# A change to a kernel

A Trainium2 kernel in raw Bass for eight cores. Each change is traced through the code before it is run; then its result is given, and at the end why.

## The inputs

From the reference program:

~~~python
D_MODEL = 2048
BATCH = 16
SEQ = 256
DEPTH = 1
DEC_BATCH = 8
DEC_SEQ = 1024
PAST_LEN = 512
GRID_W = 64
N_HEADS = 16
N_KV_HEADS = 4
HEAD_DIM = 128
ROPE_THETA = 10000.0
Q_BLOCK = 128
N_RET_HEADS = 8
RET_KEY_DIM = 128
RET_VAL_DIM = 256
RET_CHUNK = 128
D_FF = ((8 * D_MODEL // 3 + 255) // 256) * 256
EPS = 1e-6
ATTN_Q = N_HEADS * HEAD_DIM
ATTN_KV = N_KV_HEADS * HEAD_DIM
RET_QK = N_RET_HEADS * RET_KEY_DIM
RET_V = N_RET_HEADS * RET_VAL_DIM
IN_SPLITS = (ATTN_Q, ATTN_KV, ATTN_KV, RET_QK, RET_QK, RET_V, RET_V, D_MODEL, D_MODEL)
IN_OFFSETS = tuple(sum(IN_SPLITS[:i + 1]) for i in range(len(IN_SPLITS) - 1))
N_IN = sum(IN_SPLITS)
kernel_name = 'hybrid_gqa_retention_prefix_dit_step'
def setup_inputs(seed: int = 0) -> dict:
    key = jax.random.key(seed)
    ks = jax.random.split(key, 32)
    f32 = jnp.float32
    def nrm(k, shape, scale):
        return jax.random.normal(k, shape, f32) * scale
    base_decay = jnp.log(2.0 ** (5.0 + jnp.arange(N_RET_HEADS, dtype=f32)) - 1.0)
    return {
        'x_prompt': nrm(ks[0], (BATCH, SEQ, D_MODEL), 1.0),
        'x_sample': nrm(ks[1], (DEC_BATCH, DEC_SEQ, D_MODEL), 1.0),
        'cache_attn_k': nrm(ks[2], (DEC_BATCH, DEPTH, PAST_LEN, N_KV_HEADS, HEAD_DIM), 1.0),
        'cache_attn_v': nrm(ks[3], (DEC_BATCH, DEPTH, PAST_LEN, N_KV_HEADS, HEAD_DIM), 1.0),
        'state_ret_fwd': nrm(ks[4], (DEC_BATCH, DEPTH, N_RET_HEADS, RET_KEY_DIM, RET_VAL_DIM), 0.5),
        'state_ret_bwd': nrm(ks[5], (DEC_BATCH, DEPTH, N_RET_HEADS, RET_KEY_DIM, RET_VAL_DIM), 0.5),
        'c': nrm(ks[6], (DEC_BATCH, D_MODEL), 1.0),
        'c_ctx': nrm(ks[7], (D_MODEL,), 1.0),
        'norm_attn': 1.0 + nrm(ks[8], (DEPTH, D_MODEL), 0.01),
        'norm_ffn': 1.0 + nrm(ks[9], (DEPTH, D_MODEL), 0.01),
        'w_mod': nrm(ks[10], (DEPTH, D_MODEL, 6 * D_MODEL), 0.5 * D_MODEL ** -0.5),
        'b_mod': nrm(ks[11], (DEPTH, 6 * D_MODEL), 0.01),
        'w_in': nrm(ks[12], (DEPTH, D_MODEL, N_IN), D_MODEL ** -0.5),
        'q_norm': 1.0 + nrm(ks[13], (DEPTH, HEAD_DIM), 0.01),
        'k_norm': 1.0 + nrm(ks[14], (DEPTH, HEAD_DIM), 0.01),
        'ret_decay_fwd': base_decay[None, :] + nrm(ks[15], (DEPTH, N_RET_HEADS), 0.01),
        'ret_decay_bwd': base_decay[None, :] + nrm(ks[16], (DEPTH, N_RET_HEADS), 0.01),
        'ret_norm': 1.0 + nrm(ks[17], (DEPTH, RET_V), 0.01),
        'w_branch_attn': nrm(ks[18], (DEPTH, ATTN_Q, D_MODEL), ATTN_Q ** -0.5),
        'w_branch_ret': nrm(ks[19], (DEPTH, RET_V, D_MODEL), RET_V ** -0.5),
        'w_out': nrm(ks[20], (DEPTH, D_MODEL, D_MODEL), D_MODEL ** -0.5),
        'w_ffn_gate': nrm(ks[21], (DEPTH, D_MODEL, D_FF), D_MODEL ** -0.5),
        'w_ffn_up': nrm(ks[22], (DEPTH, D_MODEL, D_FF), D_MODEL ** -0.5),
        'w_ffn_down': nrm(ks[23], (DEPTH, D_FF, D_MODEL), D_FF ** -0.5),
        'final_norm': 1.0 + nrm(ks[24], (D_MODEL,), 0.01),
    }
~~~

## The kernel

This version passes the check below. Parts that the changes do not touch are left out, as marked.

~~~python
import math
from contextlib import ExitStack
import numpy as np
import concourse.bass as bass
import concourse.mybir as mybir
from concourse.bass_utils import run_bass_kernel_spmd
F32 = mybir.dt.float32
BF16 = mybir.dt.bfloat16
I32 = mybir.dt.int32
AF = mybir.ActivationFunctionType
ALU = mybir.AluOpType
AX = mybir.AxisListType
D = 2048
DFF = 5632
EPS = 1e-6
NTOK = 1536
NT = 12
# ... lines 18 to 20 left out
TB_DF, TB_MF, TB_DB, TB_MB, TB_I2, TB_XF, TB_XB, NTB = 0, 128, 256, 384, 512, 640, 768, 896
# ... lines 22 to 27 left out
    "w_in": _w_in_tiles(),
# ... lines 29 to 35 left out
def win_idx(c0):
    if c0 < 3072:
        return 2 * (c0 // 512)
    return 12 + (c0 - 3072) // 256
# ... lines 40 to 56 left out
class Buf:
    __slots__ = ("last_w", "readers", "excl", "by_eng")
    def __init__(self, excl=False):
        self.last_w = None
        self.readers = []
        self.excl = excl
        self.by_eng = {}
# ... lines 64 to 82 left out
class Kern:
# ... lines 84 to 132 left out
    def inherit(self, new, old):
        last = {}
        dmas = []
        for b in old:
            for o in ([b.last_w] if b.last_w is not None else []) + b.readers:
                if o.is_dma:
                    if o not in dmas:
                        dmas.append(o)
                elif o.eng not in last or last[o.eng].idx < o.idx:
                    last[o.eng] = o
        rs = list(last.values()) + dmas
        for b in new:
            b.readers = b.readers + rs
# ... lines 146 to 199 left out
def build():
    nc = bass.Bass("TRN2", target_bir_lowering=False)
    def din(name, shape):
        return nc.dram_tensor(name, list(shape), F32, kind="ExternalInput").ap()
    def dout(name, shape):
        return nc.dram_tensor(name, list(shape), F32, kind="ExternalOutput").ap()
# ... lines 206 to 212 left out
    rtab_d = din("rtab", [128, NTB])
# ... lines 214 to 221 left out
    def wt(nm, idx):
        (_, nk, _, nc_) = TILES[nm][idx]
        o = woffs[nm][idx]
        return wflat[nm][o:o + 128 * nk * nc_].rearrange("(p e) -> p e", p=128)
# ... lines 226 to 231 left out
    ors_d = nc.dram_tensor("ors", [16, 128, NTOK], BF16, kind="Internal").ap()
    grow_d = nc.dram_tensor("grow", [4, D], F32, kind="Internal").ap()
    x1s_d = nc.dram_tensor("x1s", [NTOK, D], F32, kind="Internal").ap()
    with ExitStack() as st0:
        K = Kern(nc, st0)
# ... lines 237 to 261 left out
        def ACT(out, in_, func, reads, writes, scale=1.0, bias=0.0, accum_out=None):
            if accum_out is None:
                K.op("act", lambda: nc.scalar.activation(out=out, in_=in_, func=func, bias=bias, scale=scale), reads, writes)
            else:
                K.op("act", lambda: nc.scalar.activation(out=out, in_=in_, func=func, bias=bias, scale=scale, accum_out=accum_out), reads, writes)
# ... lines 267 to 279 left out
        def RSUM(out, in_, reads, writes):
            K.op("dve", lambda: nc.vector.reduce_sum(out, in_, axis=AX.X), reads, writes)
# ... lines 282 to 285 left out
        def DMA(queue, out, in_, dsem, reads, writes, is_out=False):
            eng = nc.sync if queue == "sp" else nc.gpsimd
            K.dma(queue, lambda: eng.dma_start(out=out, in_=in_), dsem, reads, writes, is_out=is_out)
# ... lines 289 to 306 left out
        lg = sbt("lg", [128, 16], F32)
# ... lines 308 to 311 left out
        ssq = sbt("ssq", [128, 2, 8], F32)
# ... lines 313 to 317 left out
        st4 = sbt("st4", [128, 4, 4], F32)
        nw4 = sbt("nw4", [128, 16], F32)
        HT = (perm[0] + 31) // 32 * 32
        hT = at("hT", HT, [128, 3, 16, 512], BF16)
        WS = HT + 48 * KB
        R = WS + 32 * KB
        ident = ctab[:, CT_ID:CT_ID + 128]
        pbk = [st0.enter_context(nc.psum_tensor(f"pbk{i}", [128, 512], F32)) for i in range(8)]
        pbb = [Buf(excl=True) for _ in range(8)]
# ... lines 327 to 334 stand in the diff
        wrot = [0]
        def wload(parts, s=None):
            if s is None:
                s = wrot[0] % 4
                wrot[0] += 1
            for src, off in parts:
                ne = src.shape[1]
                DMA("pool", wsl[s][:, off:off + ne], src, wsem[s], [], [wbuf[s]])
            return wsl[s], wbuf[s]
        def wview(slot, off, nk, ncol):
            return slot[:, off:off + nk * ncol].rearrange("p (k n) -> p k n", k=nk)
# ... lines 346 to 353 left out
        mb = Buf()
        mb2 = Buf()
        hTb = [[Buf() for _ in range(16)] for _ in range(NT)]
        oasb = [[Buf() for _ in range(3)] for _ in range(16)]
        orsb = [Buf() for _ in range(8)]
        def htile(t, k):
            return hT[:, t // 4, k, (t % 4) * 128:(t % 4 + 1) * 128]
        DMA("sp", ctab[:], ctab_d[:, :], csem, [], [cb])
        DMA("sp", pcol[:], pcols_d[:, :], csem, [], [cb])
        DMA("sp", qkb[:], qkn_d.rearrange("(a d) -> a d", a=2).partition_broadcast(128), csem, [], [cb])
# ... lines 364 to 373 left out
        modq = [c + 8 * i for c in range(8) for i in range(2)] + list(range(16, 48))
        def mod_step(bank, s=None):
            cblk = modq.pop(0)
            slot, wb = wload([(wt("w_mod", cblk), 0)], s)
            wv = wview(slot, 0, 16, 256)
            ab, abb = bank
            mp = ab[:, 0:4].rearrange("p (c w) -> p c w", w=2)
            for j in range(2):
                for k in range(16):
                    MM(mp[:, j, :], wv[:, k, j * 128:(j + 1) * 128], sct[:, k, :], k == 0, k == 15, [wb, mb], [abb])
            tgt = mb if cblk < 16 else mb2
            bm = pcol[:, PC_BMOD + 2 * cblk:PC_BMOD + 2 * cblk + 2].unsqueeze(2).to_broadcast([128, 2, 2])
            TT(modt[:, 2 * cblk:2 * cblk + 2, :], mp, bm, ALU.add, [abb, cb], [tgt])
        def col(t3, j, w):
            return t3[:, j, w:w + 1]
        def acc(bk, bkb, ncols, lhs_fn, rhs_fn, nk, reads_fn, k0=0, ktot=None):
            kt = nk if ktot is None else ktot
# ... lines 391 to 397 stand in the diff
        def xs_of(t):
            return t % 4 if t < 8 else 4 + t % 2
        def xn_of(t):
            return t % 2 if t < 8 else 2 + t % 2
        def x_load(t, after=()):
            s = xs_of(t)
            DMA("sp", xsl[s][:], x_d[t * 128:(t + 1) * 128, :], xsem[s], list(after), [xb[s]])
# ... lines 405 to 410 left out
        def x_trans(t):
            q = xn_of(t)
            for k8 in range(2):
                tb_, tbb = pbk[6 + k8], pbb[6 + k8]
# ... lines 415 to 425 left out
        def modulate(c):
            for w in range(2):
                STT(gsa[:, 2 * c:2 * c + 2, w], modt[:, 16 + 2 * c:18 + 2 * c, w], 1.0, pcol[:, PC_NA + 2 * c:PC_NA + 2 * c + 2],
                    ALU.add, ALU.mult, [mb, cb], [mb])
            for k in (2 * c, 2 * c + 1):
                hs, hbs = hT[:, 0:2, k, :], [hTb[t][k] for t in range(8)]
                if k % 2 == 0:
                    ACT(hs, hs, AF.Identity, hbs + [mb], hbs, scale=col(gsa, k, 0), bias=col(modt, k, 0))
                else:
                    TS(hs, hs, col(gsa, k, 0), col(modt, k, 0), ALU.mult, ALU.add, hbs + [mb], hbs)
# ... lines 436 to 442 left out
        def start_slot():
            n = srot[0]
            srot[0] += 1
            return (4, 5, 6, 0, 1)[n % 5] if n < 10 else (4, 5, 6)[n % 3]
# ... lines 447 to 449 left out
        for t in range(8):
            if t + 1 < 8:
                x_norm(t + 1)
            if t + 4 < 8:
                x_load(t + 4)
            x_trans(t)
# ... lines 456 to 473 stand in the diff
        qTb = [[[Buf() for _ in range(NT)] for _ in range(4)] for _ in range(2)]
        pTb = [Buf() for _ in range(NPT)]
        utb, t2b, qbb, osbb, oSb = ([Buf() for _ in range(n)] for n in (4, 2, 4, 2, 2))
        ssqb, rcpb = [Buf(), Buf()], [Buf(), Buf()]
        oSsem = [K.dsem(f"oS{i}") for i in range(2)]
        tabsem = K.dsem("tab")
        cksem, cvsem = K.dsem("ck"), [K.dsem(f"cv{i}") for i in range(4)]
# ... lines 481 to 487 stand in the diff
            MEMSET(vall[:, kt, :, 128:129], 1.0, [vb[kt]])
        def build_tab(dst, dstb, i):
            nb = qkb[:, i, :].unsqueeze(1).to_broadcast([128, 8, 128])
            TT(dst[:, 0, :, :], qtab[:, 0, :, :], nb, ALU.mult, [qtabb, cb], [dstb])
            for hh in range(2):
                for qq in range(2):
                    o_ = hh * 64 + qq * 32
                    s_ = hh * 64 + (1 - qq) * 32
                    TT(dst[:, 1, :, o_:o_ + 32], qtab[:, 1, :, o_:o_ + 32],
                       qkb[:, i, s_:s_ + 32].unsqueeze(1).to_broadcast([128, 8, 32]), ALU.mult, [qtabb, cb], [dstb])
        build_tab(ktab, ktabb, 1)
        build_tab(qtab, qtabb, 0)
        KO = 6
        def kproj_mm(t, bk, bkb, k0, nk):
# ... lines 502 to 511 stand in the diff
                    x_load(t, [hTb[0][2 * c]])
            for t in range(KO):
                kproj_mm(t, pbk[t], pbb[t], 2 * c, 2)
# ... lines 515 to 517 left out
        def pool_bank(lst, hold=False):
            while lst[brot[0] % len(lst)] in held:
# ... lines 520 to 524 left out
            return pbk[i], pbb[i]
        def release(bk):
            held.difference_update([i for i in range(8) if pbk[i] is bk])
        def z_front(bk, bkb, t, tab, tabb, ni):
            i = zc[0]
# ... lines 530 to 536 stand in the diff
                tt_, ttb = t2[i % 2], t2b[i % 2]
                TT(u3, z3, tab[:, 0, t, :].unsqueeze(1).to_broadcast([128, 4, 128]), ALU.mult, [bkb, tabb], [ub])
                zv = bk[:].rearrange("p (g h q d) -> p g h q d", g=4, h=2, q=2)[:, :, :, ::-1, :]
                ov = tt_[:].rearrange("p (g h q d) -> p g h q d", g=4, h=2, q=2)
                tv = tab[:, 1, t, :].rearrange("p (h q d) -> p h q d", h=2, q=2)
                for hh in range(2):
                    TT(ov[:, :, hh, :, :], zv[:, :, hh, :, :], tv[:, hh, :, :].unsqueeze(1).to_broadcast([128, 4, 2, 32]), ALU.mult,
                       [bkb, tabb], [ttb])
# ... lines 545 to 551 stand in the diff
            return i
        def z_scale(i, t, kout):
            p2 = (i // 2) % 2
            rv = rst[:, p2, (i % 2) * 4:(i % 2) * 4 + 4].unsqueeze(2).to_broadcast([128, 4, 128])
            u3 = ut[i % 4][:].rearrange("p (g d) -> p g d", g=4)
            TT(qb[i % 4][:].rearrange("p (g d) -> p g d", g=4), u3, rv, ALU.mult, [utb[i % 4], ssqb[p2]], [qbb[i % 4]])
            if kout and t >= 8:
                TT(u3, u3, rv, ALU.mult, [utb[i % 4], ssqb[p2]], [utb[i % 4]])
                DMA("sp", nk_d[(t - 8) * 128:(t - 7) * 128, :], ut[i % 4][:], utsem[i % 4], [utb[i % 4]], [], is_out=True)
        def z_trans(i, t, bank, dstT, dstTb):
            tb_, tbb = bank
# ... lines 563 to 609 left out
        ALLB = [0, 1, 2, 3, 4, 5, 6, 7]
        brot[0] = 6
        kg = proj_gen(kpair, range(8), ktab, ktabb, 1, kT, kTb, ALLB, pre=KO, step=16)
        def v_tile(t):
            bk, bkb = pool_bank(ALLB)
            acc(bk, bkb, 512, lambda k: htile(t, k), lambda k: vpair[k // 8][0][:, k % 8, :], 16,
                lambda k: [hTb[t][k], vpair[k // 8][1]])
            src = bk[:].rearrange("p (g d) -> p g d", g=4)
            if t % 2 == 0 or t >= 8:
                CPA(vall[:, t, :, 0:128], src, [bkb], [vb[t]])
            else:
                CPV(vall[:, t, :, 0:128], src, [bkb], [vb[t]])
            if t >= 8:
# ... lines 623 to 629 stand in the diff
        for t in range(8):
            for _ in range(3):
                if not kdone and next(kg, "done") == "done":
# ... lines 633 to 655 left out
        for c in range(4):
            DMA("pool", vall[:, 12 + c, :, 0:128], cv_d[c * 128:(c + 1) * 128, :].rearrange("p (g d) -> p g d", g=4), cvsem[c], [], [vb[12 + c]])
        K.inherit([ckb], [wbuf[5]])
        DMA("pool", cksl[:], ck_d.rearrange("(c p) n -> p c n", p=128), cksem, [], [ckb])
# ... lines 660 to 668 left out
        def ck_trans(c):
            tb_, tbb = pool_bank(ALLB)
# ... lines 671 to 681 left out
        uc = [0]
        pti = [0]
        def attn_gen(g):
# ... lines 685 to 711 left out
            def quad_items(hl, blk, kts, slots):
# ... lines 713 to 733 left out
                def out():
                    tb_, tbb = pool_bank([5, 6, 7])
                    tpv = tb_[:].bitcast(BF16)
                    for i in range(4):
                        TRP(tpv[:, i * 128:(i + 1) * 128], ob_[:, i, :], identb[:], [obb_, cb], [tbb])
                    CPA(oS[un % 2][:], tpv[:, 0:512], [tbb], [oSb[un % 2]])
                    DMA("sp", oas_d[4 * g + hl, :, blk * 512:(blk + 1) * 512], oS[un % 2][:], oSsem[un % 2], [oSb[un % 2]], [oasb[4 * g + hl][blk]])
# ... lines 741 to 744 left out
            def pop(n):
                while pvq and n > 0:
                    kind, f = pvq.pop(0)
                    if kind == "mm":
                        f()
                        n -= 1
                        nmm[0] -= 1
                    elif kind == "nrm":
                        f()
                    else:
                        delayed.append([3, f])
                while pvq and pvq[0][0] != "mm":
                    kind, f = pvq.pop(0)
                    if kind == "nrm":
                        f()
                    else:
                        delayed.append([3, f])
# ... lines 762 to 794 left out
        def weave(main, main_total, fill, fill_total):
            want, got, alive = 0.0, 0.0, True
            for w in main:
                want += w / main_total * fill_total
                while alive and got < want:
                    c = next(fill, None)
                    if c is None:
                        alive = False
                    else:
                        got += c
# ... lines 805 to 829 stand in the diff
        vrb = [[Buf() for _ in range(NT)] for _ in range(2)]
        XFb, XBb, DCb = ([Buf() for _ in range(8)] for _ in range(3))
        kzfb, kzbb, rtabb, tmb = Buf(), Buf(), Buf(), Buf()
        Sfbb, Sbbb = [Buf() for _ in range(NT)], [Buf() for _ in range(NT)]
        S32b = [Buf() for _ in range(6)]
        scsb = [Buf() for _ in range(3)]
        ontb = [Buf() for _ in range(2)]
        orSb = [Buf() for _ in range(2)]
        stb = [Buf(), Buf()]
        ssem = [K.dsem(f"st{i}") for i in range(6)]
        orsem = [K.dsem("orS0"), K.dsem("orS1")]
        rtsem = K.dsem("rtab")
        def v_gen(h, s, zbanks, step):
            pp = h % 2
            slot2, wb2 = wload([(wt("w_in", win_idx(5120 + 256 * h)), 0)], s)
            wv = wview(slot2, 0, 16, 256)
            for t in range(NT):
                bk, bkb = pool_bank(zbanks, True)
                for k0 in range(0, 16, step):
                    acc(bk, bkb, 256, lambda k: htile(t, k), lambda k: wv[:, k, :], step, lambda k: [hTb[t][k], wb2], k0=k0, ktot=16)
                    if k0 + step < 16:
                        yield 0.109 * step
                release(bk)
                if t % 2 == 0:
                    CPA(vr[pp][:, t, :], bk[:, 0:256], [bkb], [vrb[pp][t]])
# ... lines 855 to 862 stand in the diff
                if len(modq):
                    mod_step(pool_bank([5, 6, 7]), 4)
                    yield 0.8
        for g in range(4):
            if g < 3:
                fill = proj_gen(qpairs[g + 1], range(NT), qtab, qtabb, 0, qT[(g + 1) % 2], qTb[(g + 1) % 2], [5, 6, 7],
                                mods=(0, 1, 3, 5, 6, 8, 10), step=4)
                ft = 12 * 3.46 + 6 * 0.45 + 7 * 0.8
            else:
                fill = v01()
                ft = 2 * 20.9 + 1.6
# ... lines 874 to 892 stand in the diff
        def rt8(o):
            return rtab[:, o:o + 128].unsqueeze(1).to_broadcast([128, 8, 128])
        def build_dc():
            TT(DC[:], DC[:], rt8(TB_MF), ALU.mult, DCb + [rtabb], DCb)
# ... lines 897 to 909 stand in the diff
            for w in range(2):
                STT(gsf[:, :, w], modt[:, 64:80, w], 1.0, pcol[:, PC_NF:PC_NF + 16], ALU.add, ALU.mult, [mb2, cb], [mb2])
                for gi, c0 in ((0, 32), (1, 80)):
                    TS(gst3[:, 2 * w + gi, :], modt[:, c0:c0 + 16, w], 0.5 if gi == 0 else 1.0, None, ALU.mult, None, [mb2], [gstb])
            bk, bkb = pbank()
            TRP(bk[0:64, 0:128], gst[:], ident, [gstb, cb], [bkb])
            CPV(gTt[:], bk[0:64, 0:128], [bkb], [gstb])
            DMA("sp", grow_d.rearrange("g (k p) -> (g k) p", p=128), gTt[:], grsem, [gstb], [growb])
        def pbank():
            return pool_bank([0, 1, 5])
# ... lines 920 to 924 left out
        def rproj_gen(h):
            pp = h % 2
# ... lines 927 to 930 left out
            for nb in range(3):
# ... lines 932 to 938 left out
                acc(bk, bkb, 512, lambda k: wqk[:, k, 0:128], lambda k: hT[:, nb, k, :], 16, hr)
                z3 = bk[:].rearrange("p (c t) -> p c t", c=4)
                CPA(qrT[pp][:, blk], bk[:], [bkb], [qrb[pp][nb]])
                TT(qf[pp][:, blk].rearrange("p (c t) -> p c t", c=4), z3, xf, ALU.mult, [bkb, XFb[h]], [qfb[pp][nb]])
                TT(qbw[pp][:, blk].rearrange("p (c t) -> p c t", c=4), z3, xbk, ALU.mult, [bkb, XBb[h]], [qbwb[pp][nb]])
                yield 3.46
            if h == 0:
                build_dc()
# ... lines 947 to 961 stand in the diff
                for c in range(6):
                    cc = 6 * c6 + c
                    TRP(tpv[:, c * 128:(c + 1) * 128], krT[pp][:, cc * 128:(cc + 1) * 128], identb[:], [krb[pp][cc // 4], cb], [tbb])
                src = tpv[:, 0:768].rearrange("p (c d) -> p c d", c=6)
# ... lines 966 to 978 stand in the diff
            def sp_step(s, i):
                c0 = 8 + 2 * s
                sl = 2 + 2 * s
                if i == 0:
                    ab, abb = umm(c0, c0 + 1)
                    CPV(S32[:, sl:sl + 2, :].rearrange("p a b -> p (a b)"), ab[:], [abb], [S32b[sl], S32b[sl + 1]])
                    CPA(Sfb[:, c0 + 1, :], S32[:, sl, :], [S32b[sl]], [Sfbb[c0 + 1]])
                    CPA(Sbb[:, c0, :], S32[:, sl + 1, :], [S32b[sl + 1]], [Sbbb[c0]])
                else:
                    ab, abb = umm(c0 + 1, c0)
                    STT(S32[:, sl, :], S32[:, sl, :], gch[:, h:h + 1], ab[:, 0:256], ALU.mult, ALU.add, [S32b[sl], abb, mb], [S32b[sl]])
                    STT(S32[:, sl + 1, :], S32[:, sl + 1, :], gch[:, 8 + h:9 + h], ab[:, 256:512], ALU.mult, ALU.add,
                        [S32b[sl + 1], abb, mb], [S32b[sl + 1]])
            CPA(Sfb[:, 0, :], S32[:, 0, :], [S32b[0]], [Sfbb[0]])
            CPA(Sbb[:, 7, :], S32[:, 1, :], [S32b[1]], [Sbbb[7]])
            for i in range(7):
                ab, abb = umm(i, 7 - i)
                STT(S32[:, 0, :], S32[:, 0, :], gch[:, h:h + 1], ab[:, 0:256], ALU.mult, ALU.add, [S32b[0], abb, mb], [S32b[0]])
                STT(S32[:, 1, :], S32[:, 1, :], gch[:, 8 + h:9 + h], ab[:, 256:512], ALU.mult, ALU.add, [S32b[1], abb, mb], [S32b[1]])
# ... lines 998 to 1003 stand in the diff
                if i in (4, 5, 6):
                    q = i - 4
                    bk, bkb = bo_bank()
                    for j in range(4):
                        c = q * 4 + j
                        MM(bk[:, j * 128:(j + 1) * 128], krT[pp][:, c * 128:(c + 1) * 128], qrT[pp][:, c * 128:(c + 1) * 128], True, True,
                           [krb[pp][q], qrb[pp][q]], [bkb])
                    TT(scs[q][:].rearrange("p (c t) -> p c t", c=4), bk[:].rearrange("p (c t) -> p c t", c=4),
                       DC[:, h, :].unsqueeze(1).to_broadcast([128, 4, 128]), ALU.mult, [bkb, DCb[h]], [scsb[q]])
                    yield 0.8
            if h + 1 < 8:
                for i, d_ in enumerate((sf_d, sb_d)):
                    DMA("sp", S32[:, i, :], d_[h + 1, :, :], ssem[i], [], [S32b[i]])
            for s in range(2):
                for i, d_ in enumerate((nsf_d, nsb_d)):
                    DMA("sp", d_[s, h, :, :], S32[:, 2 + 2 * s + i, :], ssem[2 + 2 * s + i], [S32b[2 + 2 * s + i]], [], is_out=True)
# ... lines 1020 to 1042 left out
            def apply(cp, st_):
# ... lines 1044 to 1046 left out
                nb_ = [stb[i]]
                y_ = rsqrt(nw[:, i, :], 2, nb_)
                for e2 in range(2):
# ... lines 1050 to 1056 stand in the diff
                        o_ = e * 512 + j * 128
                        TRP(tpv[:, o_:o_ + 128], ont[q % 2][:, j, e * 128:(e + 1) * 128], identb[:], [ontb[q % 2], cb], [tbb])
                for e in range(2):
                    if q == 0:
                        dst, dstb = or0[:, 2 * h + e, :], or0b[2 * h + e]
                    else:
                        dst, dstb = orS[pp][:, e, (q - 1) * 512:q * 512], orSb[pp]
                    STT(dst, tpv[:, e * 512:(e + 1) * 512], pcol[:, PC_RN + 2 * h + e:PC_RN + 2 * h + e + 1],
                        sgT[pp][:, e, q * 512:(q + 1) * 512], ALU.mult, ALU.mult, [tbb, cb, sgb[pp][e][q]], [dstb])
            cur = head(0)
            yield 0.5
            for cp in range(6):
                nx = head(cp + 1) if cp < 5 else None
                stats(cp, cur)
                yield 1.5
                apply(cp, cur)
                yield 2.0
                if cp in (2, 4):
# ... lines 1075 to 1083 stand in the diff
        for h in range(7):
            both(chain_gen(h), rproj_gen(h + 1), rproj_time(h + 1))
            if h == 0:
# ... lines 1087 to 1100 stand in the diff
        tAb, sgab = [[Buf(), Buf()] for _ in range(2)], [Buf(), Buf()]
        sgrb = [[Buf(), Buf()] for _ in range(2)]
        xnnb = [Buf(), Buf()]
        x1b = [[Buf() for _ in range(4)] for _ in range(4)]
        bcgb = Buf()
        tBb = [Buf(), Buf()]
        st4b, nw4b = [Buf() for _ in range(4)], Buf()
        x1sb = [[Buf() for _ in range(4)] for _ in range(3)]
        x1sem = [K.dsem(f"x1{i}") for i in range(4)]
# ... lines 1110 to 1117 stand in the diff
                DMA("sp", oaB[:, 8 * i:8 * i + 8, :], oas_d[8 * i:8 * i + 8, :, b * 512:(b + 1) * 512].rearrange("k p t -> p k t"), ldsem[i],
                    [oasb[k][b] for k in range(8 * i, 8 * i + 8)], oaBb[8 * i:8 * i + 8])
        def load_or(b):
            for i in range(2):
                DMA("sp", orB[:, 8 * i:8 * i + 8, :], ors_d[8 * i:8 * i + 8, :, b * 512:(b + 1) * 512].rearrange("k p t -> p k t"), ldsem[2 + i],
                    [orsb[h] for h in range(4 * i, 4 * i + 4)], orBb[8 * i:8 * i + 8])
# ... lines 1124 to 1172 left out
        def out_proj(b):
            for n in range(4):
                ns = slice(n * 512, (n + 1) * 512)
# ... lines 1176 to 1191 left out
        def x_in(b):
            for t in range(4):
                DMA("sp", x1[:, t, :], x_d[b * 512 + t * 128:b * 512 + (t + 1) * 128, :], x1sem[t], [], x1b[t])
        def x_spill(b):
            for t in range(4):
                DMA("sp", x1s_d[b * 512 + t * 128:b * 512 + (t + 1) * 128, :], x1[:, t, :], x1sem[t], x1b[t], [x1sb[b][t]])
        def h2_front(b, t, y_):
            TS(xnn[t % 2][:], x1[:, t, :], y_[:, t:t + 1], None, ALU.mult, None, x1b[t] + [nw4b], [xnnb[t % 2]])
        def h2_trans(b, t):
            for k8 in range(2):
                tb_, tbb = pbk[6 + k8], pbb[6 + k8]
# ... lines 1203 to 1220 left out
        def tail_steps(b):
# ... lines 1222 to 1232 left out
            yield
        def load_bcg(row):
            DMA("sp", bcg[:], grow_d[row, :].partition_broadcast(128), bcsem, [growb], [bcgb])
        load_oa(0)
        c0 = C_gen(0, True)
        def first14():
            for _ in range(14):
# ... lines 1240 to 1256 stand in the diff
                next(tl)
                x_in_done = False
                for v_ in C_gen(b, False):
                    if v_ is not None and v_[1] >= 1:
                        next(tl, None)
                        if v_[1] == 4:
                            x_in(b)
                            if b == 2:
                                load_bcg(2)
            out_proj(b)
            if b < 2:
                load_oa(b + 1)
# ... lines 1269 to 1283 stand in the diff
            for t in range(4):
                DMA("sp", x1[:, t, :], x1s_d[b * 512 + t * 128:b * 512 + (t + 1) * 128, :], x1sem[t], [x1sb[b][t]], x1b[t])
        def ffn_up(b, tl):
            for ti in range(22):
                slot, wb = wload([(wt("w_g", ti), 0)])
                wv = wview(slot, 0, 16, 256)
                s_ = su[ti % 2]
                hr = lambda k: [hTb[4 * b + i][k] for i in range(4)]
                for e in range(2):
                    bk, bkb = dbank()
                    acc(bk, bkb, 512, lambda k: wv[:, k, e * 128:(e + 1) * 128], lambda k: hT[:, b, k, :], 16, lambda k: [wb] + hr(k))
                    ACT(s_[:, e, :], bk[:], AF.Silu, [bkb], [sub[ti % 2][e]])
                slot, wb = wload([(wt("w_u", ti), 0)])
                wv = wview(slot, 0, 16, 256)
                for e in range(2):
                    ci = 2 * ti + e
                    bk, bkb = dbank()
                    acc(bk, bkb, 512, lambda k: wv[:, k, e * 128:(e + 1) * 128], lambda k: hT[:, b, k, :], 16, lambda k: [wb] + hr(k))
# ... lines 1302 to 1307 stand in the diff
            for n in range(4):
                ns = slice(n * 512, (n + 1) * 512)
                bks = [(pbk[4 * (n % 2) + t], pbb[4 * (n % 2) + t]) for t in range(4)]
                for kc in range(6):
                    nk = 8 if kc < 5 else 4
                    slot, wb = wload([(wt("w_d", 6 * n + kc), 0)])
                    wv = wview(slot, 0, nk, 512)
                    for t in range(4):
                        for kk in range(nk):
                            k = 8 * kc + kk
                            MM(bks[t][0][:], hid[:, k, t * 128:(t + 1) * 128], wv[:, kk, :], k == 0, k == 43, [wb, hidb[k]], [bks[t][1]])
                for t in range(4):
# ... lines 1320 to 1326 stand in the diff
                for i, t in enumerate(ts):
                    STT(x1[:, t, :], x1[:, t, :], y_[:, i:i + 1], bcf[:], ALU.mult, ALU.mult, x1b[t] + [nw4b, bcfb], x1b[t])
                    DMA("sp", y_d[b * 512 + t * 128:b * 512 + (t + 1) * 128, :], x1[:, t, :], x1sem[t], x1b[t], [], is_out=True)
        for b in range(3):
# ... lines 1331 to 1372 left out
def kernel(x_prompt, x_sample, cache_attn_k, cache_attn_v, state_ret_fwd, state_ret_bwd, c, c_ctx,
# ... lines 1374 to 1377 left out
    ctab, rtab, rope = _const_table()
# ... lines 1379 to 1428 left out
~~~

## The check

Each version is built for the chip and then run in the instruction-level simulator with its race detector on. The run must end, and the outputs must be finite and agree with the reference within bounds. A version can fail by a data race, a semaphore race, a deadlock, NaN or inf, wrong values, a read of memory that it has not written, or a refusal by the build. The simulator fills memory that was never written with NaN and refuses most reads of bytes that still belong to an earlier tile.

## Change 1, to the kernel above

~~~diff
--- before.py
+++ after.py
@@ -327,8 +327,8 @@
         def r(name, kb, shape, dt):
             return at(name, R + int(kb * KB), shape, dt)
         wsl = [at(f"wsl{i}", WS + 8 * KB * i, [128, 4096], BF16) for i in range(4)]
-        wsl.append(r("wsl4", 113, [128, 4096], BF16))
-        for i, kb in enumerate((42, 53, 73, 81)):
+        wsl.append(r("wsl4", 112, [128, 4096], BF16))
+        for i, kb in enumerate((43, 54, 74, 82)):
             wsl.append(r(f"wsl{5 + i}", kb, [128, 4096], BF16))
         wbuf = [Buf() for _ in wsl]
         wsem = [K.dsem(f"w{i}") for i in range(len(wsl))]
@@ -391,7 +391,7 @@
             for k in range(k0, k0 + nk):
                 MM(bk[:, 0:ncols], lhs_fn(k), rhs_fn(k), k == 0, k == kt - 1, reads_fn(k), [bkb])
         xsl = [r(f"xsl{i}", 8 * i, [128, D], F32) for i in range(4)] + [at(f"xslp{i}", WS + 8 * KB * (2 + i), [128, D], F32) for i in range(2)]
-        xn = [r("xn0", 91, [128, D], BF16), r("xn1", 95, [128, D], BF16), r("xnp0", 109, [128, D], BF16), r("xnp1", 61, [128, D], BF16)]
+        xn = [r("xn0", 92, [128, D], BF16), r("xn1", 96, [128, D], BF16), r("xnp0", 108, [128, D], BF16), r("xnp1", 62, [128, D], BF16)]
         xb, xsem = [Buf() for _ in range(6)], [K.dsem(f"x{i}") for i in range(6)]
         xnb = [Buf() for _ in range(4)]
         ssb = [Buf() for _ in range(4)]
@@ -456,18 +456,19 @@
             mod_step((pbk[t % 4], pbb[t % 4]), start_slot())
         kT = r("kT", 0, [128, 4, 2048], BF16)
         vall = r("vall", 16, [128, 16, 4, 129], BF16)
-        qtab = r("qtab", 33, [128, 2, 8, 128], F32)
-        qT = [r("qT0", 53, [128, 4, NTOK], BF16), r("qT1", 41, [128, 4, NTOK], BF16)]
+        qtab = r("qtab", 34, [128, 2, 8, 128], F32)
+        qT = [r("qT0", 54, [128, 4, NTOK], BF16), r("qT1", 42, [128, 4, NTOK], BF16)]
         NPT = 26
-        pT = [r(f"pT{i}", 65 + i, [128, 512], BF16) for i in range(NPT)]
-        ktab = r("ktab", 65, [128, 2, 8, 128], F32)
-        sq = r("sq", 91, [128, 512], F32)
-        ut = [r(f"ut{i}", 93 + 2 * i, [128, 512], F32) for i in range(4)]
-        t2 = [r(f"t2{i}", 101 + 2 * i, [128, 512], F32) for i in range(2)]
-        qb = [r(f"qb{i}", 105 + i, [128, 512], BF16) for i in range(4)]
-        osb = [r(f"osb{i}", 109 + i, [128, 4, 128], BF16) for i in range(2)]
-        oS = [r(f"oS{i}", 111 + i, [128, 512], BF16) for i in range(2)]
-        cksl = r("cksl", 41, [128, 4, 512], BF16)
+        pT = [r(f"pT{i}", 66 + i, [128, 512], BF16) for i in range(NPT)]
+        ktab = r("ktab", 66, [128, 2, 8, 128], F32)
+        sq = r("sq", 32.5, [128, 512], BF16)
+        ut = [r(f"ut{i}", 92 + 2 * i, [128, 512], F32) for i in range(4)]
+        t2 = [r(f"t2{i}", 100 + 2 * i, [128, 512], F32) for i in range(2)]
+        qb = [r(f"qb{i}", 104 + i, [128, 512], BF16) for i in range(4)]
+        osb = [r(f"osb{i}", 108 + i, [128, 4, 128], BF16) for i in range(2)]
+        oS = [r(f"oS{i}", 110 + i, [128, 512], BF16) for i in range(2)]
+        cksl = r("cksl", 42, [128, 4, 512], BF16)
+        rtab = r("rtab", 120, [128, NTB], F32)
         kTb = [[Buf() for _ in range(16)] for _ in range(4)]
         vb = [Buf() for _ in range(16)]
         qtabb, ktabb, sqb, ckb = Buf(), Buf(), Buf(), Buf()
@@ -481,7 +482,7 @@
         utsem = [K.dsem(f"ut{i}") for i in range(4)]
         flat = lambda x: [b for y in x for b in y]
         K.inherit(flat(kTb) + vb, xb[0:4])
-        K.inherit([sqb] + utb + t2b, xnb[0:2])
+        K.inherit(utb + t2b, xnb[0:2])
         kpair = wpair("w_in", win_idx(2048), 7)
         DMA("sp", qtab[:], rope_d[:, :, :, :], tabsem, [], [qtabb])
         for kt in range(16):
@@ -502,10 +503,15 @@
             acc(bk, bkb, 512, lambda k: htile(t, k), lambda k: kpair[k // 8][0][:, k % 8, :], nk,
                 lambda k: [hTb[t][k], kpair[k // 8][1]], k0=k0, ktot=16)
         vpair = None
+        def mods_to(n):
+            while 48 - len(modq) < n:
+                mod_step((pbk[6 + len(modq) % 2], pbb[6 + len(modq) % 2]), start_slot())
+        mods_to(2)
+        modulate(0)
         for c in range(8):
-            while 48 - len(modq) < 2 * c + 2:
-                mod_step((pbk[6 + len(modq) % 2], pbb[6 + len(modq) % 2]), start_slot())
-            modulate(c)
+            if c < 7:
+                mods_to(2 * c + 4)
+                modulate(c + 1)
             if c == 4:
                 vpair = wpair("w_in", win_idx(2560), 0)
                 for t in range(8, 10):
@@ -530,7 +536,9 @@
             zc[0] += 1
             u, ub = ut[i % 4], utb[i % 4]
             p2 = (i // 2) % 2
-            ACT(sq[:], bk[:], AF.Square, [bkb], [sqb])
+            for g in range(4):
+                gs = slice(g * 128, (g + 1) * 128)
+                ACT(sq[:, gs], bk[:, gs], AF.Square, [bkb], [sqb, ssqb[p2]], accum_out=ssq[:, p2, (i % 2) * 4 + g:(i % 2) * 4 + g + 1])
             z3 = bk[:].rearrange("p (g d) -> p g d", g=4)
             u3 = u[:].rearrange("p (g d) -> p g d", g=4)
             if t < 8:
@@ -545,7 +553,6 @@
                 TT(u[:], u[:], tt_[:], ALU.add, [ub, ttb], [ub])
             else:
                 TT(u3, z3, qkb[:, ni, :].unsqueeze(1).to_broadcast([128, 4, 128]), ALU.mult, [bkb, cb], [ub])
-            RSUM(ssq[:, p2, (i % 2) * 4:(i % 2) * 4 + 4], sq[:].rearrange("p (g d) -> p g d", g=4), [sqb], [ssqb[p2]])
             if i % 2 == 1:
                 ACT(rst[:, p2, :], ssq[:, p2, :], AF.Ln, [ssqb[p2]], [ssqb[p2]], scale=1.0 / 128, bias=EPS)
                 ACT(rst[:, p2, :], rst[:, p2, :], AF.Exp, [ssqb[p2]], [ssqb[p2]], scale=-0.5)
@@ -623,7 +630,7 @@
                 u, ub = nvst[t % 4], nvb[t % 4]
                 CPV(u[:], bk[:], [bkb], [ub])
                 DMA("sp", nv_d[(t - 8) * 128:(t - 7) * 128, :], u[:], utsem[t % 4], [ub], [], is_out=True)
-        nvst = [r(f"nvst{i}", 53 + 2 * i, [128, 512], F32) for i in range(4)]
+        nvst = [r(f"nvst{i}", 54 + 2 * i, [128, 512], F32) for i in range(4)]
         nvb = [Buf() for _ in range(4)]
         K.inherit(nvb, [wbuf[6]])
         kdone = False
@@ -805,25 +812,24 @@
             if alive:
                 run(fill)
         or0 = r("or0", 0, [128, 16, 512], BF16)
-        PO = (16, 34)
-        qrT = [r(f"qrT{i}", PO[i], [128, NTOK], BF16) for i in range(2)]
-        qf = [r(f"qf{i}", PO[i] + 3, [128, NTOK], BF16) for i in range(2)]
-        qbw = [r(f"qbw{i}", PO[i] + 6, [128, NTOK], BF16) for i in range(2)]
-        krT = [r(f"krT{i}", PO[i] + 9, [128, NTOK], BF16) for i in range(2)]
-        sgT = [r(f"sgT{i}", PO[i] + 12, [128, 2, NTOK], BF16) for i in range(2)]
-        vr = [r(f"vr{i}", 53 + 6 * i, [128, NT, 256], BF16) for i in range(2)]
-        XF = r("XF", 65, [128, 8, 128], F32)
-        XB = r("XB", 69, [128, 8, 128], F32)
-        DC = r("DC", 73, [128, 8, 128], F32)
-        kzf = r("kzf", 77, [128, NT, 128], BF16)
-        kzb = r("kzb", 80, [128, NT, 128], BF16)
-        Sfb = r("Sfb", 83, [128, NT, 256], BF16)
-        Sbb = r("Sbb", 89, [128, NT, 256], BF16)
-        S32 = r("S32", 95, [128, 6, 256], F32)
-        scs = [r(f"scs{i}", 101 + i, [128, 512], BF16) for i in range(3)]
-        ont = [r(f"ont{i}", 104 + 2 * i, [128, 4, 256], BF16) for i in range(2)]
-        orS = [r("orS0", 117, [128, 2, 1024], BF16), r("orS1", 108, [128, 2, 1024], BF16)]
-        rtab = r("rtab", 113, [128, NTB], F32)
+        qrT = [r(f"qrT{i}", (16, 42)[i], [128, NTOK], BF16) for i in range(2)]
+        qf = [r(f"qf{i}", (19, 45)[i], [128, NTOK], BF16) for i in range(2)]
+        qbw = [r(f"qbw{i}", (22, 48)[i], [128, NTOK], BF16) for i in range(2)]
+        krT = [r(f"krT{i}", (25, 51)[i], [128, NTOK], BF16) for i in range(2)]
+        sgT = [r(f"sgT{i}", (28, 70)[i], [128, 2, NTOK], BF16) for i in range(2)]
+        vr = [r(f"vr{i}", 54 + 6 * i, [128, NT, 256], BF16) for i in range(2)]
+        XF = r("XF", 34, [128, 8, 128], F32)
+        XB = r("XB", 38, [128, 8, 128], F32)
+        DC = r("DC", 66, [128, 8, 128], F32)
+        kzf = r("kzf", 76, [128, NT, 128], BF16)
+        kzb = r("kzb", 79, [128, NT, 128], BF16)
+        Sfb = r("Sfb", 82, [128, NT, 256], BF16)
+        Sbb = r("Sbb", 88, [128, NT, 256], BF16)
+        S32 = r("S32", 94, [128, 6, 256], F32)
+        scs = [r(f"scs{i}", 100 + i, [128, 512], BF16) for i in range(3)]
+        ont = [r(f"ont{i}", 103 + 2 * i, [128, 4, 256], BF16) for i in range(2)]
+        orS = [r("orS0", 111, [128, 2, 1024], BF16), r("orS1", 107, [128, 2, 1024], BF16)]
+        tmB = r("tmB", 115, [128, 8, 128], F32)
         or0b = [Buf() for _ in range(16)]
         qrb, qfb, qbwb, krb = ([[Buf() for _ in range(3)] for _ in range(2)] for _ in range(4))
         sgb = [[[Buf() for _ in range(3)] for _ in range(2)] for _ in range(2)]
@@ -855,8 +861,13 @@
                 else:
                     CPV(vr[pp][:, t, :], bk[:, 0:256], [bkb], [vrb[pp][t]])
                 yield 0.109 * step
+        DMA("sp", rtab[:], rtab_d[:, :], rtsem, [], [rtabb])
         def v01():
             K.inherit(flat(vrb), flat(qTb[0]))
+            K.inherit(XFb + XBb, [qtabb])
+            for hh in range(8):
+                ACT(XF[:, hh, :], rtab[:, TB_XF:TB_XF + 128], AF.Exp, [rtabb, mb], [XFb[hh]], scale=lg[:, hh:hh + 1])
+                ACT(XB[:, hh, :], rtab[:, TB_XB:TB_XB + 128], AF.Exp, [rtabb, mb], [XBb[hh]], scale=lg[:, 8 + hh:9 + hh])
             for h in range(2):
                 for x in v_gen(h, 2 + h, [5, 6, 7], 8):
                     yield x
@@ -874,19 +885,15 @@
             weave(attn_gen(g), 104.0, fill, ft)
             if g < 2:
                 qpairs[g + 2] = wpair("w_in", win_idx(512 * (g + 2)), 2 - 2 * (g % 2))
-        attn_bufs = flat(kTb) + vb + [qtabb] + flat(qTb[1])
+        att = flat(kTb) + vb + flat(qTb[1])
+        wk_ = utb + t2b + qbb + osbb + oSb
         K.inherit(or0b, flat(kTb))
-        K.inherit(flat(qrb) + flat(qfb) + flat(qbwb) + flat(krb) + flat(sgb[0]) + flat(sgb[1]), attn_bufs)
-        K.inherit(XFb + XBb + DCb + [kzfb, kzbb] + Sfbb + Sbbb, pTb)
-        K.inherit(Sbbb + S32b + scsb + ontb + orSb + [tmb], [sqb] + utb + t2b + qbb + osbb + oSb)
-        K.inherit([rtabb] + orSb, [wbuf[4]])
-        DMA("sp", rtab[:], rtab_d[:, :], rtsem, [], [rtabb])
+        K.inherit(flat(qrb) + flat(qfb) + flat(qbwb) + flat(krb) + flat(sgb[0]), att + [sqb])
+        K.inherit(DCb + flat(sgb[1]) + [kzfb, kzbb] + Sfbb + Sbbb, pTb)
+        K.inherit(S32b + scsb + ontb + orSb, wk_)
+        K.inherit(orSb + [tmb], [wbuf[4]])
         for i, d_ in enumerate((sf_d, sb_d)):
             DMA("sp", S32[:, i, :], d_[0, :, :], ssem[i], [], [S32b[i]])
-        tmB = r("tmB", 104, [128, 8, 128], F32)
-        for h in range(8):
-            ACT(XF[:, h, :], rtab[:, TB_XF:TB_XF + 128], AF.Exp, [rtabb, mb], [XFb[h]], scale=lg[:, h:h + 1])
-            ACT(XB[:, h, :], rtab[:, TB_XB:TB_XB + 128], AF.Exp, [rtabb, mb], [XBb[h]], scale=lg[:, 8 + h:9 + h])
         for h in range(8):
             ACT(DC[:, h, :], rtab[:, TB_DF:TB_DF + 128], AF.Exp, [rtabb, mb], DCb, scale=lg[:, h:h + 1])
             ACT(tmB[:, h, :], rtab[:, TB_DB:TB_DB + 128], AF.Exp, [rtabb, mb], [tmb], scale=lg[:, 8 + h:9 + h])
@@ -897,13 +904,11 @@
             TT(tmB[:], tmB[:], rt8(TB_MB), ALU.mult, [tmb, rtabb], [tmb])
             TT(DC[:], DC[:], tmB[:], ALU.add, DCb + [tmb], DCb)
             TT(DC[:], DC[:], rt8(TB_I2), ALU.add, DCb + [rtabb], DCb)
-            K.inherit(orSb, [rtabb])
-            K.inherit(ontb, [tmb])
-        gst = r("gst", 52, [128, 64], F32)
-        gTt = r("gTt", 52.25, [64, 128], F32)
+        gst = r("gst", 119, [128, 64], F32)
+        gTt = r("gTt", 119.25, [64, 128], F32)
         growb, gstb = Buf(), Buf()
         grsem = K.dsem("grow")
-        K.inherit([gstb], flat(qTb[1]))
+        K.inherit([gstb], [wbuf[4]])
         def mod_rows():
             assert not modq
             gst3 = gst[:].rearrange("p (g k) -> p g k", g=4)
@@ -947,15 +952,6 @@
             if h >= 2:
                 for x in v_gen(h, None, [0, 1, 5], 16):
                     yield x
-            slot3, wb3 = wload([(wt("w_in", win_idx(7168 + 256 * h)), 0)])
-            wgv = wview(slot3, 0, 16, 256)
-            for e in range(2):
-                for nb in range(3):
-                    bk, bkb = pbank()
-                    acc(bk, bkb, 512, lambda k: wgv[:, k, e * 128:(e + 1) * 128], lambda k: hT[:, nb, k, :], 16,
-                        lambda k: [wb3] + [hTb[4 * nb + i][k] for i in range(4)])
-                    ACT(sgT[pp][:, e, nb * 512:(nb + 1) * 512], bk[:], AF.Silu, [bkb], [sgb[pp][e][nb]])
-                    yield 3.46
             for c6 in range(2):
                 tb_, tbb = pbank()
                 tpv = tb_[:].bitcast(BF16)
@@ -966,13 +962,25 @@
                 TS(kzf[:, 6 * c6:6 * c6 + 6, :], src, zt[:, h:h + 1], None, ALU.mult, None, [tbb, mb], [kzfb])
                 ACT(kzb[:, 6 * c6:6 * c6 + 6, :], src, AF.Identity, [tbb, mb], [kzbb], scale=zt[:, 8 + h:9 + h])
                 yield 0.4
+            slot3, wb3 = wload([(wt("w_in", win_idx(7168 + 256 * h)), 0)])
+            wgv = wview(slot3, 0, 16, 256)
+            for e in range(2):
+                for nb in range(3):
+                    bk, bkb = pbank()
+                    acc(bk, bkb, 512, lambda k: wgv[:, k, e * 128:(e + 1) * 128], lambda k: hT[:, nb, k, :], 16,
+                        lambda k: [wb3] + [hTb[4 * nb + i][k] for i in range(4)])
+                    ACT(sgT[pp][:, e, nb * 512:(nb + 1) * 512], bk[:], AF.Silu, [bkb], [sgb[pp][e][nb]])
+                    yield 3.46
         def rproj_time(h):
             return 12 * 3.46 + 0.8 + (20.9 if h >= 2 else 0.0)
         CHAIN_W = 7 * 1.4 + 4 * 0.8 + 3 * 0.8 + 6 * 3.5 + 3 * 1.0
+        held_last = []
         def chain_gen(h):
             pp = h % 2
             def umm(c, c2):
-                ab, abb = pbk[4], pbb[4]
+                ui = (4, 7)[uc[0] % 2]
+                uc[0] += 1
+                ab, abb = pbk[ui], pbb[ui]
                 MM(ab[:, 0:256], kzf[:, c, :], vr[pp][:, c, :], True, True, [kzfb, vrb[pp][c]], [abb])
                 MM(ab[:, 256:512], kzb[:, c2, :], vr[pp][:, c2, :], True, True, [kzbb, vrb[pp][c2]], [abb])
                 return ab, abb
@@ -998,6 +1006,9 @@
                 CPA(Sfb[:, i + 1, :], S32[:, 0, :], [S32b[0]], [Sfbb[i + 1]])
                 CPA(Sbb[:, 6 - i, :], S32[:, 1, :], [S32b[1]], [Sbbb[6 - i]])
                 yield 1.4
+                if i == 2 and held_last:
+                    held_last.pop()()
+                    yield 0.8
                 if i in (1, 2, 3, 4):
                     sp_step((i - 1) // 2, (i - 1) % 2)
                     yield 0.8
@@ -1050,7 +1061,7 @@
                     o_ = bo[:, e2 * 256:(e2 + 1) * 256]
                     TS(ont[q % 2][:, 2 * i + e2, :], o_, mv[:, i, e2, 0:1], y_[:, e2:e2 + 1], ALU.subtract, ALU.mult, [bob] + nb_, [ontb[q % 2]])
             def out(q):
-                tb_, tbb = pbk[7], pbb[7]
+                tb_, tbb = pbank()
                 tpv = tb_[:].bitcast(BF16)
                 for e in range(2):
                     for j in range(4):
@@ -1075,9 +1086,13 @@
                     out(cp // 2 - 1)
                     yield 1.0
                 cur = nx
-            out(2)
-            yield 0.5
-            DMA("sp", ors_d[2 * h:2 * h + 2, :, 512:NTOK].rearrange("e p t -> p e t"), orS[pp][:], orsem[pp], [orSb[pp]], [orsb[h]])
+            def last():
+                out(2)
+                DMA("sp", ors_d[2 * h:2 * h + 2, :, 512:NTOK].rearrange("e p t -> p e t"), orS[pp][:], orsem[pp], [orSb[pp]], [orsb[h]])
+            if h < 7:
+                held_last.append(last)
+            else:
+                last()
         def both(main, fill, ft):
             weave(main, CHAIN_W, fill, ft)
         run(rproj_gen(0))
@@ -1087,14 +1102,14 @@
                 mod_rows()
         oaB = r("oaB", 16, [128, 16, 512], BF16)
         orB = or0
-        mT = r("mT", 34, [128, 16, 512], BF16)
-        tA = [r(f"tA{i}", (53, 113)[i], [128, 2, 512], F32) for i in range(2)]
-        xnn = [r(f"xnn{i}", 57 + 4 * i, [128, D], BF16) for i in range(2)]
-        sga = r("sga", 65, [128, 2, 512], F32)
-        sgr = [r(f"sgr{i}", 69 + 4 * i, [128, 2, 512], F32) for i in range(2)]
-        x1 = r("x1", 77, [128, 4, D], F32)
-        bcg = r("bcg", 109, [128, D], F32)
-        tB = [r(f"tB{i}", 117 + 2 * i, [128, 512], F32) for i in range(2)]
+        mT = r("mT", 60, [128, 16, 512], BF16)
+        tA = [r(f"tA{i}", (54, 119)[i], [128, 2, 512], F32) for i in range(2)]
+        xnn = [r(f"xnn{i}", (42, 119)[i], [128, D], BF16) for i in range(2)]
+        sga = r("sga", 34, [128, 2, 512], F32)
+        sgr = [r(f"sgr{i}", (38, 115)[i], [128, 2, 512], F32) for i in range(2)]
+        x1 = r("x1", 76, [128, 4, D], F32)
+        bcg = r("bcg", 46, [128, D], F32)
+        tB = [r(f"tB{i}", 111 + 2 * i, [128, 512], F32) for i in range(2)]
         oaBb = [Buf() for _ in range(16)]
         orBb = or0b
         mTb = [Buf() for _ in range(16)]
@@ -1110,8 +1125,9 @@
         ldsem = [K.dsem(f"ld{i}") for i in range(4)]
         bcsem = K.dsem("bcg")
         K.inherit(oaBb, qrb[0] + qfb[0] + qbwb[0] + krb[0] + flat(sgb[0]))
-        K.inherit(tAb[0] + sgab + flat(sgrb), vrb[0] + XFb + XBb + DCb)
-        K.inherit(tAb[1], [rtabb])
+        K.inherit(tAb[0], vrb[0])
+        K.inherit(sgab + sgrb[0], XFb + XBb)
+        K.inherit(sgrb[1] + tAb[1], [tmb, gstb, rtabb])
         K.inherit(tBb, [orSb[0]])
         def load_oa(b):
             for i in range(2):
@@ -1240,17 +1256,15 @@
                 next(c0)
                 yield 3.46
         weave(chain_gen(7), CHAIN_W, first14(), 14 * 3.46)
-        K.inherit(mTb, qrb[1] + qfb[1] + qbwb[1] + krb[1] + flat(sgb[1]))
-        K.inherit(xnnb, flat(vrb))
-        late_bufs = [kzfb, kzbb] + Sfbb + Sbbb + S32b + scsb + ontb + orSb + [tmb, rtabb]
-        K.inherit(flat(x1b) + [bcgb], late_bufs)
+        K.inherit(mTb, vrb[1] + DCb + flat(sgb[1]))
+        K.inherit([xnnb[0], bcgb], qrb[1] + qfb[1] + qbwb[1] + krb[1])
+        K.inherit(flat(x1b), [kzfb, kzbb] + Sfbb + Sbbb + S32b + scsb + ontb + orSb)
         dense_banks[0] = [0, 1, 2, 3, 4, 5]
         x_in(0)
-        bcg_done = False
+        load_bcg(0)
         for v_ in c0:
-            if v_ == ("cg", 1):
-                K.inherit([bcgb], tAb[1])
-                load_bcg(0)
+            pass
+        K.inherit([xnnb[1]], tAb[1])
         for b in range(3):
             if b > 0:
                 tl = tail_steps(b - 1)
@@ -1269,15 +1283,17 @@
                 load_or(b + 1)
             x_spill(b)
         hid = r("hid", 0, [128, 44, 512], BF16)
-        bcf = r("bcf", 44, [128, D], F32)
-        su = [r(f"su{i}", 65 + 2 * i, [128, 2, 512], BF16) for i in range(2)]
+        bcf = r("bcf", 60, [128, D], F32)
+        su = [r(f"su{i}", 68 + 2 * i, [128, 2, 512], BF16) for i in range(2)]
         hidb = [Buf() for _ in range(44)]
         bcfb = Buf()
         sub = [[Buf(), Buf()] for _ in range(2)]
         bcfsem = K.dsem("bcf")
-        K.inherit(hidb, orBb + oaBb + mTb)
-        K.inherit([bcfb], mTb + [gstb])
-        K.inherit(flat(sub), sgab)
+        K.inherit(hidb, orBb + oaBb + sgab + flat(sgrb))
+        K.inherit([bcfb] + flat(sub), mTb)
+        junk = [r(f"junk{i}", 58 + i, [128, 512], BF16) for i in range(2)]
+        junkb = [Buf(), Buf()]
+        K.inherit(junkb, vrb[0])
         DMA("sp", bcf[:], fnr_d.partition_broadcast(128), bcfsem, [], [bcfb])
         load_bcg(1)
         def x1_in(b):
@@ -1302,6 +1318,8 @@
                     TT(hid[:, ci, :], bk[:], s_[:, e, :], ALU.mult, [bkb, sub[ti % 2][e]], [hidb[ci]])
                 if tl is not None and ti >= 1:
                     next(tl, None)
+                    if ti == 12:
+                        K.inherit(hidb[42:44], [xnnb[0]])
                 if ti == 12:
                     x1_in(b)
         def ffn_down(b):
@@ -1320,7 +1338,7 @@
                     tb2, tb2b = tmpf()
                     TT(tb2[:], bks[t][0][:], bcg[:, ns], ALU.mult, [bks[t][1], bcgb], [tb2b])
                     TT(x1[:, t, ns], x1[:, t, ns], tb2[:], ALU.add, [x1b[t][n], tb2b], [x1b[t][n]])
-                    ACT(xnn[t % 2][:, ns], x1[:, t, ns], AF.Square, [x1b[t][n]], [st4b[t], xnnb[t % 2]], accum_out=st4[:, t, n:n + 1])
+                    ACT(junk[t % 2][:], x1[:, t, ns], AF.Square, [x1b[t][n]], [st4b[t], junkb[t % 2]], accum_out=st4[:, t, n:n + 1])
         def y_out(b):
             for ts in ((0, 1), (2, 3)):
                 y_ = row_rstd(list(ts))
~~~

### Trace

1. Hunks in order.
- wsl4–8 and xn move by 1 KiB.
- qtab, qT, pT, ktab, ut, t2, qb, osb, oS, cksl and nvst shift. sq becomes bf16 at 32.5, and rtab moves to 120.
- sq leaves one inherit.
- `mods_to` runs modulation one block ahead, in banks 6 and 7.
- Square now uses `accum_out`; RSUM is dropped.
- The retention map is rewritten. The rtab load, XF and XB move before or into `v01`.
- The inherit list is rewritten, and gst moves to 119.
- kz transposes precede the gate in `rproj_gen`.
- `umm` alternates banks 4 and 7; `out` uses `pbank()`.
- `out(2)` and its store are deferred through `held_last`.
- Phase C and FFN maps and inherits are rewritten; junk is added.

2. Space. The top of R goes from 121 KiB to 123.5 KiB (rtab 120 + 896·4 B). HT depends on `perm[0]`, whose contributors are mostly left out, so the total cannot be formed.

3. Early map.
- qtab 34–42, qT1 42–54, qT0 54–66, pT 66–92, ut 92–100, t2 100–104, qb 104–108, osb and oS 108–112, wsl4 112–120: adjacent, no overlaps among those live together.
- vall is 16·4·129·2 = 16512 B, ending at 32.125, so sq at 32.5–33.5 is clear. xsl ends at 32.
- ut over xn0 and xn1 (92–100) keeps `K.inherit(utb + t2b, xnb[0:2])`.

4. `mods_to`. `modq` yields 0, 8, 1, 9, …; `modulate(c+1)` needs blocks c+1 and c+9, which are the first 2c+4 steps. At c=0 the target is 4, at c=3 it is 10, at c=6 it is 16. Steps n=8 and 9 use slots 0 and 1 at c=3, before `vpair` is loaded at c=4. kproj uses banks 0–5, so 6 and 7 are free.

5. Square with accumulator. Four writes give columns (i%2)·4+g of ssq in F32, over 128 elements each. Ln reads all eight only when i is odd. ACT is now both producer and consumer of ssq; the Trainium skill warns that a ScalarE accumulator read by the next op without a semaphore is stale. Does the code order it? `[sqb, ssqb[p2]]` is declared as written and Ln reads `ssqb[p2]`; the wait logic of `K.op` is left out, but the Ln→Exp pair on rst makes the same demand.

6. rtab, XF, XB. rtab at 120 lies above wsl4's end. `K.inherit(XFb + XBb, [qtabb])` runs at v01's first step, in g=3, after the last qtab read was emitted in g=2's fill.

7. Sbb is 88–94, so 92–94 lies on ut0, yet `Sbbb` inherits only `pTb`. Is that a race? Sbb[8] and Sbb[10] there are written by CPA from S32 slots, which a CPV wrote on DVE. ut0's last printed accesses are DVE ops earlier in that queue, and its nk stores were already awaited by later DVE writes. Waiting on the CPV therefore covers them. Other regions match: sgT0 28–34 has vb and sqb; sgT1 70–76, DC, kzf, kzb and Sfb have pTb; orS0 111–115 has oSb and wbuf[4]; tmB 115–119 and gst have wbuf[4].

8. kz moved earlier. kzf is single and `chain_gen(h)` still reads it. For h=0, fill totals 42.3 against CHAIN_W 39.4. The last `umm` (i=6) is emitted after weight 13.2, so want = 14.2 and five fill steps (17.3) have run. kz writes come in the seventh step, which needs want above 20.76. For h≥1 v_gen adds 20.9 ahead of kz, and want is about 22. The reads come first.

9. `held_last` in the middle of the loop. `out(2)` of head h−1 reads `sgT[pp]` of that head's parity, which `rproj_gen(h+1)` overwrites. It is emitted after i=2's yield, when want is about 8 for long fills, whereas the gate follows kz at beyond 41. ont[0] is rewritten only in later `apply` calls. Heads 0 to 5 are safe.

10. `held_last` at the end of the loop. Head 6 takes `held_last.append(last)`, since 6 < 7. The loop `for h in range(7)` ends and no printed line empties the list. So head 6's `out(2)` is emitted inside `chain_gen(7)` at i=2. Between the two stand `K.inherit(oaBb, qrb[0] + qfb[0] + qbwb[0] + krb[0] + flat(sgb[0]))` and `load_oa(0)`.

11. Bytes. Head 6 has pp=0; sgT0 is at 28–34. `sgT[pp][:, e, q * 512:(q + 1) * 512]` with q=2, e=0 starts at 28 + 1024·2 B = 30 KiB and ends at 31. oaB is 16–32 with 1 KiB per block k, so block 14 is exactly 30–31. `load_oa(0)` with i=1 writes blocks 8–15 there. e=1 (33–34) is outside.

12. Does anything hold the DMA until that STT? `inherit` copies `b.last_w` and `b.readers` as they stand at the call. The STT of `out(2)` is not yet emitted, so for `sgb[0]` the list covers only the Silu write and the reads of `out(0)` and `out(1)`. The STT in turn reads `sgb[0][e][2]`, which knows only the Silu write. No wait is derived in either direction.

13. Is there an incidental order? The STT follows its PE transposes. If PE had already waited on the oaB load for a matmul, the load would precede the read and the result would be plainly wrong values. first14 totals 48.44; want after 1.4, 2.8, 3.6 and 5.0 is 1.72, 3.44, 4.43 and 6.15, so exactly two C_gen units precede `out(2)`. Their content is left out. The buffers (one sga, two tA) suggest that the two gate halves, which read hT, come first; then PE has not yet waited on oaB. The old `out(2)` ran inside chain 6, ahead of the inherit.

14. Remaining places.
- mT 60–76 inherits vrb[1], DCb and sgb[1]; x1 76–108 covers kzf to orS1.
- xnn0 and bcg 42–54 inherit the odd-parity projections; xnn1 takes tA1's bytes after c0 ends.
- hid blocks 42–43 overlap xnn0, and the inherit at ti=12 precedes their write at ti=21.
- junk 58–60 lies on vr0's tail, inherited.
- Banks 4 and 7 for `umm` are tracked by pbb.

15. Weighing. One fault stands on every schedule: head 6's deferred `out(2)` reads sgT0 bytes 30–31 KiB while the oaB load, already emitted, writes them with no wait between. The forecast is a data race between that DMA write and the DVE read. If the first C_gen units do use oaB, the same fault would surface as wrong values.

Verdict before the run: it fails with a data race (chance of passing: 4 in 100).

### Result

The version read memory that it had not written, or went out of bounds.

~~~text
RuntimeError: Attempt to read data for sbuf tensor sb_sgT0_104_146 (id: 109) accessed memory that's potentially conflicting with
  - sb_oaB_126_168 (line 247, 
~~~

## Trying a fix

Steps 10 to 12 found it. The read of `sb_sgT0_104_146` (id 109) is head 6's late `out(2)`; `sb_oaB_126_168` is `load_oa(0)`'s tile. The message is cut after line 247. The store from orS0 also misses `K.inherit(tBb, [orSb[0]])`. Ending deferral at head 5 puts both accesses before the inherits.

~~~diff
--- before.py
+++ after.py
@@ -1090,5 +1090,5 @@
                 out(2)
                 DMA("sp", ors_d[2 * h:2 * h + 2, :, 512:NTOK].rearrange("e p t -> p e t"), orS[pp][:], orsem[pp], [orSb[pp]], [orsb[h]])
-            if h < 7:
+            if h < 6:
                 held_last.append(last)
             else:
~~~

Head 6's transposes, its two STTs and its store are now emitted in `chain_gen(6)`, so the inherits for oaB and tB cover the STTs and the store. Heads 0 to 5 stay deferred, and each is flushed at i=2 of the next chain. No space changes, and `chain_gen(7)` merely skips one 0.8 yield. The remaining risk is a hidden fault in the new phase C or FFN maps, such as the xnn0 bytes under hid, whose last use rests on left-out steps of `tail_steps`. Chance of passing: 77 in 100.

The patched version passed the check.

The run confirms that the refusal is gone and that no other check fails; the patched version was not run on a chip. The patch cures the fault: the load and tB's first writes now wait for head 6's last accesses. It gives up the deferral of head 6 alone. Emptying `held_last` after the loop, before `K.inherit(oaBb, ...)`, would order them too (not run). The pass does not prove each left-out use of xnn0 separately.

## Why change 1 failed

The rule comes from the check's description and the code of `inherit`: most reads of bytes that another tensor has taken are refused, and `inherit` hands on only the accesses recorded when it is called. Before the change, head 6 ran `out(2)` and its store inside its own chain, so both were recorded before the inherits for oaB and tB.

A chip could be harmed too (not run): no printed line orders that DMA write with the VectorE read, so attention data could serve as the gate.

The trace in hindsight. Steps 10 to 12 reached the cause, and the numbers of steps 10 to 13 recount.

Step 15 went wrong in the class: "The forecast is a data race between that DMA write and the DVE read." It assumed that the race detector would speak first, with wrong values as the only alternative. The check as printed also "refuses most reads of bytes that still belong to an earlier tile", and this VectorE read of bytes that hold another tile's data falls under that refusal. The read goes through sgT0 after the load into oaB has been emitted, so that refusal had to be weighed, and it was not.

The closing sentence of step 15, "would surface as wrong values", falls for the same reason, and so does step 13's "the result would be plainly wrong values": even if the load had been awaited, the read would still go through sgT0 over oaB's data.

The trace also stopped at one pair of tensors. Head 6's deferred store reads orS0 at 111 to 115, and `K.inherit(tBb, [orSb[0]])` is called before that store is emitted, so it misses it in the same way. The patched version mends both.

To carry over. When work is deferred past a loop, check each `inherit` and load emitted before it finally runs, because `inherit` records only the accesses already emitted. If the late access reads a tensor whose bytes another tensor has since taken, expect this checker's conflicting-tile refusal as well as a race report.
